# A change to a kernel

A Trainium2 kernel in raw Bass for eight cores. Each change is traced through the code before it is run; then its result is given, and at the end why.

## The inputs

From the reference program:

~~~python
D_MODEL = 2048
BATCH = 4
SEQ = 2048
DEPTH = 1
DEC_BATCH = 128
DEC_SEQ = 8
PAST_LEN = 8192
D_CONV = D_MODEL // 2
CONV_WIDTH = 3
HEAD_DIM = 64
N_HEADS = (D_MODEL // 2) // HEAD_DIM
N_KV_HEADS = N_HEADS // 4
GROUP = N_HEADS // N_KV_HEADS
D_ATTN = N_HEADS * HEAD_DIM
D_KV = N_KV_HEADS * HEAD_DIM
WINDOW = 128
NUM_BUCKETS = 32
MAX_DISTANCE = 128
D_FF = -(-8 * D_MODEL // (3 * 256)) * 256
EPS = 1e-6
SPLIT_SIZES = (D_CONV, D_CONV, D_CONV, D_ATTN, D_KV, D_KV, D_MODEL, D_MODEL)
D_IN_PROJ = 3 * D_CONV + D_ATTN + 2 * D_KV + 2 * D_MODEL
def setup_inputs(seed: int = 0) -> dict:
    key = jax.random.key(seed)
    ks = jax.random.split(key, 20)
    f32 = jnp.float32
    wc = min(WINDOW, PAST_LEN)
    def nrm(k, shape, scale):
        return jax.random.normal(k, shape, f32) * scale
    return {
        'x_prompt': nrm(ks[0], (BATCH, SEQ, D_MODEL), 1.0),
        'x_sample': nrm(ks[1], (DEC_BATCH, DEC_SEQ, D_MODEL), 1.0),
        'cache_k': nrm(ks[2], (DEPTH, DEC_BATCH, wc, N_KV_HEADS, HEAD_DIM), 1.0),
        'cache_v': nrm(ks[3], (DEPTH, DEC_BATCH, wc, N_KV_HEADS, HEAD_DIM), 1.0),
        'state_conv': nrm(ks[4], (DEPTH, DEC_BATCH, CONV_WIDTH - 1, D_CONV), 1.0),
        'rel_bias': nrm(ks[5], (NUM_BUCKETS, N_HEADS), 0.5),
        'w_in': nrm(ks[6], (DEPTH, D_MODEL, D_IN_PROJ), D_MODEL ** -0.5),
        'w_conv': nrm(ks[7], (DEPTH, CONV_WIDTH, D_CONV), CONV_WIDTH ** -0.5),
        'w_conv_out': nrm(ks[8], (DEPTH, D_CONV, D_MODEL), D_CONV ** -0.5),
        'sinks': nrm(ks[9], (DEPTH, N_HEADS), 0.5),
        'w_attn_out': nrm(ks[10], (DEPTH, D_ATTN, D_MODEL), D_ATTN ** -0.5),
        'w_o': nrm(ks[11], (DEPTH, D_MODEL, D_MODEL), D_MODEL ** -0.5),
        'g_mix': 1.0 + nrm(ks[12], (DEPTH, D_MODEL), 0.02),
        'g_ffn': 1.0 + nrm(ks[13], (DEPTH, D_MODEL), 0.02),
        'w_gate': nrm(ks[14], (DEPTH, D_MODEL, D_FF), D_MODEL ** -0.5),
        'w_up': nrm(ks[15], (DEPTH, D_MODEL, D_FF), D_MODEL ** -0.5),
        'w_down': nrm(ks[16], (DEPTH, D_FF, D_MODEL), D_FF ** -0.5),
        'g_final': 1.0 + nrm(ks[17], (D_MODEL,), 0.02),
    }
~~~

## The kernel

This version passes the check below. Parts that the changes do not touch are left out, as marked.

~~~python
import math
from contextlib import ExitStack
import numpy as np
import concourse.bass as bass
import concourse.mybir as mybir
from concourse.bass_utils import run_bass_kernel_spmd
F32 = mybir.dt.float32
BF16 = mybir.dt.bfloat16
AF = mybir.ActivationFunctionType
ALU = mybir.AluOpType
AX = mybir.AxisListType
D = 2048
DFF = 5632
DIN = 8704
NCORES = 8
# ... lines 16 to 18 left out
EXT = TR + 128
NSEQ = 16
EPS = 1e-6
NEG = -30000.0
KC = D // 128
NW = 6
# ... lines 25 to 41 left out
def build():
    nc = bass.Bass("TRN2", target_bir_lowering=False)
    def din(name, shape):
        return nc.dram_tensor(name, list(shape), F32, kind="ExternalInput").ap()
    def dout(name, shape):
        return nc.dram_tensor(name, list(shape), F32, kind="ExternalOutput").ap()
    x_ext = din("x_ext", [EXT, D])
# ... lines 49 to 51 left out
    w_in = din("w_in", [D, DIN])
# ... lines 53 to 59 left out
    g_mix = din("g_mix", [1, D])
    g_ffn = din("g_ffn", [1, D])
    g_fin = din("g_fin", [1, D])
    rel_ext = din("rel_ext", [33, 16])
# ... lines 64 to 67 left out
    ident_d = din("ident", [128, 128])
# ... lines 69 to 78 left out
    with stack:
        arena = stack.enter_context(nc.sbuf_tensor("arena", [128, SB_BYTES // 2], BF16))
        psum = stack.enter_context(nc.psum_tensor("psum", [128, 8, 512], F32))
        def sem(name):
            return stack.enter_context(nc.semaphore(name))
        def at(off, shape, dt):
            n = 4 if dt == F32 else 2
            for s in shape:
                n *= s
            assert off % 64 == 0 and off + n <= SB_BYTES, (off, shape)
            ap = arena[:, off // 2:(off + n) // 2]
            if dt == F32:
                ap = ap.bitcast(F32)
            if len(shape) == 2:
                ap = ap.rearrange("p (a b) -> p a b", a=shape[0])
            elif len(shape) == 3:
                ap = ap.rearrange("p (a b c) -> p a b c", a=shape[0], b=shape[1])
            return ap
        def bank(b):
            return psum[:, b, :]
        def bank16(b):
            return psum[:, b, :].bitcast(BF16)
        def bcast_rows(ap2d, n):
            return bass.AP(ap2d.tensor, ap2d.offset, [[0, n]] + [list(x) for x in ap2d.ap[1:]])
        g_bc = at(0, [D], F32)
        ident_f = at(8192, [128], F32)
        ident_b = at(8704, [128], BF16)
        sink_bc = at(8960, [16], F32)
        hsel = at(9024, [16], F32)
        hmask = at(9088, [1], F32)
        wcv = at(9152, [3, 8], F32)
        stat = at(9280, [64], F32)
        sink_col = at(9536, [1], F32)
        tmp16 = at(9600, [16], F32)
        bias_s = at(9664, [136], F32)
        rel = at(10240, [16], F32)
        tt = at(10304, [383], F32)
        tr = at(11840, [383], F32)
        W0 = 13824
        wslots = [at(W0 + i * 8192, [4096], BF16) for i in range(NW)]
        R0 = 63488
        def KB(x):
            return R0 + int(x * 1024)
        xnT = at(KB(0), [KC, EXT], BF16)
        qT = at(KB(40), [8, TR], BF16)
        aT = at(KB(58), [8, TR], BF16)
        kz = at(KB(76), [2, 2, EXT], BF16)
# ... lines 126 to 141 stand in the diff
        uo_p = at(L2 + 4800, [8, 2], F32)
        chal = at(L2 + 4864, [2], F32)
        uo_s = at(L2 + 4928, [8, 32], F32)
        scT = at(L2 + 5952, [8, 32], F32)
        csb = [at(L2 + 6976 + i * 2048, [512], F32) for i in range(2)]
        t1b = [at(L2 + 11072 + i * 2048, [512], F32) for i in range(2)]
        t2b = at(L2 + 15168, [512], F32)
        sct = at(KB(137), [1024], F32)
        cst_p = at(KB(137), [1024], F32)
        cst_s = at(KB(141), [1024], F32)
        kvo = [at(i * 2048, [512], F32) for i in range(2)]
        pn = at(4096, [NSEQ, 128], BF16)
        attnT = qT
        sbs = [at(KB(137) + i * 2048, [512], F32) for i in range(3)]
        pts = at(KB(143), [2, 2, 2 * 128], BF16).rearrange("p b u (k t) -> p b u k t", k=2)
        pbs = [at(10304 + i * 1024, [2, 256], BF16) for i in range(2)]
        pq = [at(12352 + i * 256, [128], BF16) for i in range(2)]
        hm_b = at(12864, [128], BF16)
        ptq = at(13120, [256], BF16)
        NVB = 10
        ckb = [at(W0 + q // 4 * 8192 + 6144 + q % 4 * 512, [256], BF16) for q in range(NSEQ)]
        vsb = [at(W0 + (4 + i // 2) * 8192 + 6144 + i % 2 * 1024, [2, 2, 128], BF16) for i in range(4)]
        vsb += [at(KB(96) + i * 1024, [2, 2, 128], BF16) for i in range(6)]
        kts = [at(KB(102) + i * 512, [2, 128], BF16) for i in range(2)]
        sbq = at(KB(103), [136], F32)
        mergedT = at(KB(76), [KC, TR], BF16)
        sg = [at(KB(112) + i * 2048, [512], F32) for i in range(4)]
        mm = [at(KB(120) + i * 2048, [512], F32) for i in range(4)]
        h_acc = at(KB(0), [9, D], F32)
        hnT = at(KB(76), [KC, TR], BF16)
        hn_b = [at(KB(112) + i * 4096, [D], BF16) for i in range(2)]
        hjunk = at(KB(120), [D], BF16)
        guT = [at(KB(112) + i * 9216, [4, TR], BF16) for i in range(2)]
        NSG = 4
        sgl = [at(KB(130) + i * 2048, [512], F32) for i in range(NSG)]
        yjunk = at(KB(138), [512], BF16)
# ... lines 178 to 184 stand in the diff
        loads += [(1, p_cb, (n // 2 + 1) * 3) for n in range(16)]
        loads += [(1 + n % 3 // 2, p_mg, (n // 3 + 1) * 24) for n in range(24)]
        loads += [(1, p_wo, (n // 2 + 1) * 9) for n in range(8)]
        PHASES = [("gu", 0)]
        for j in range(NJ - 2):
# ... lines 190 to 192 left out
        for kind, j in PHASES:
            if kind == "gu":
                W_GU[j] = len(loads)
                loads += [(1, p_gu, (j * 2 + n // 2 + 1) * 12) for n in range(4)]
            else:
                W_DN[j] = len(loads)
                loads += [(1, p_dn, j * 36 + (n + 1) * 18) for n in range(2)]
        landed = []
# ... lines 201 to 212 stand in the diff
        st_cst, st_kvo, st_win = sem("st_cst"), sem("st_kvo"), sem("st_win")
        p_l, v_t, v_m, a_e, v_r, v_n, p_t, a_p, p_o, a_o = (sem("at_" + n) for n in ("l", "t", "m", "e", "r", "n", "pt", "p", "po", "o"))
        ld_k, ld_v = sem("ld_k"), [sem(f"ld_v{i}") for i in range(NVB)]
        sp_b, sv_k, sv_t, sv_m, sv_p, sv_o, sa_e, sv_r, sv_n = (sem("sm_" + n) for n in ("b", "k", "t", "m", "p", "o", "e", "r", "n"))
        a_mg, v_mg = sem("a_mg"), sem("v_mg")
        h_in, v_wo = [sem(f"h_in{i}") for i in range(9)], sem("v_wo")
        c_g2, c_g3 = sem("c_g2"), sem("c_g3")
        m_sq, m_rs, m_xb, m_tp, m_ev0, m_ev1 = (sem("m_" + n) for n in ("sq", "rs", "xb", "tp", "ev0", "ev1"))
        a_gu, v_gu, v_dn = sem("a_gu"), sem("v_gu"), sem("v_dn")
        v_nr, v_mr, v_fr = sem("v_nr"), sem("v_mr"), sem("v_fr")
        f_sq, f_rs, f_y, st_y = sem("f_sq"), sem("f_rs"), sem("f_y"), [sem(f"st_y{i}") for i in range(4)]
        v_ns = sem("v_ns")
        NT2 = 36 * (NJ - 2)
        bank_read = []
        for kind, j in PHASES[:-2]:
            for n in range(12 if kind == "gu" else 36):
                if kind == "gu":
                    bank_read += [(a_gu, 12 * j + n + 1), (v_gu, 12 * j + n + 1)]
                else:
                    bank_read.append((v_dn, 36 * j + n + 1))
# ... lines 233 to 238 stand in the diff
            for x in (1, 2):
                main_read += [(a_cc, 3 * c + x + 1), (v_u, 3 * c + x + 1), (v_a, 3 * c + x + 1)]
        def cv_bank(c, r):
            return bank((24 + 7 * c + r) % 3)
        NQS, NCS = 35, 104
# ... lines 244 to 252 left out
        for kind, j in PHASES[:-1]:
            if kind == "gu":
                gate_bank += [(n + 2 * i) % 8 for i in range(12)]
                n += 24
            else:
                down_bank += [(n + i) % 8 for i in range(36)]
                n += 36
# ... lines 260 to 282 stand in the diff
            e.dma_start(out=vnp_out, in_=kvo[0][:, 256:512]).then_inc(st_kvo, 16)
            e.wait_ge(a_kvo, 2)
            for s in range(NSEQ):
                e.dma_start(out=ks_out[s, 120:128, :], in_=kvo[1][s * 8:(s + 1) * 8, 0:256]).then_inc(st_kvo, 16)
                e.dma_start(out=vs_out[s, 120:128, :], in_=kvo[1][s * 8:(s + 1) * 8, 256:512]).then_inc(st_kvo, 16)
# ... lines 288 to 294 left out
            for i in range(9):
                e.dma_start(out=h_acc[:, i, :], in_=x_ext[128 + i * 128:128 + (i + 1) * 128, :]).then_inc(h_in[i], 16)
            e.wait_ge(st_kvo, 16 * 34)
            e.dma_start(out=g_bc, in_=bcast_rows(g_ffn, 128)).then_inc(c_g2, 16)
            e.wait_ge(m_xb, 9)
            e.dma_start(out=g_bc, in_=bcast_rows(g_fin, 128)).then_inc(c_g3, 16)
# ... lines 301 to 314 left out
        def _(e):
            def slot(n):
                if n >= NW:
                    _, used, count = loads[n - NW]
                    e.wait_ge(used, count)
                return wslots[n % NW], w_in_sem[n % NW]
            def load(n, src, r0, nk, c0, ncols):
                t, s = slot(n)
                e.dma_start(out=t[:, 0:nk * ncols].rearrange("p (k n) -> p k n", k=nk),
                            in_=src[r0:r0 + nk * 128, c0:c0 + ncols].rearrange("(k p) n -> p k n", p=128)).then_inc(s, 16)
            def conv_load(c):
                for kh in range(2):
                    load(W_CONV + 2 * c + kh, w_in, kh * 1024, 8, CV0 + c * 384, 384)
            def cache_keys(q):
                e.dma_start(out=ckb[q], in_=ck[q]).then_inc(ld_k, 16)
            def cache_values(q):
                if q >= NVB:
                    e.wait_ge(sp_b, q - NVB + 5)
# ... lines 333 to 346 stand in the diff
                e.memset(pbs[i].rearrange("p u k -> p (u k)"), 0.0).then_inc(g_z, 1)
                e.memset(pq[i], 0.0).then_inc(g_z, 1)
            conv_load(0)
            conv_load(1)
            for q in range(NSEQ):
                cache_keys(q)
            conv_load(2)
            for i in range(4):
                e.memset(vsb[i].rearrange("p i u c -> p (i u c)"), 0.0).then_inc(g_z, 1)
            e.wait_ge(g_z, 12)
# ... lines 357 to 361 left out
            for i in range(4, NVB):
                e.memset(vsb[i].rearrange("p i u c -> p (i u c)"), 0.0).then_inc(g_z, 1)
            e.wait_ge(g_z, 8 + NVB)
# ... lines 365 to 381 left out
            for nb in range(4):
                load(W_O + 2 * nb, w_o, 0, 8, nb * 512, 512)
                load(W_O + 2 * nb + 1, w_o, 1024, 8, nb * 512, 512)
            for kind, j in PHASES:
                if kind == "gu":
                    for hp in range(2):
                        load(W_GU[j] + 2 * hp, w_g, 0, KC, j * 512 + hp * 256, 256)
                        load(W_GU[j] + 2 * hp + 1, w_u, 0, KC, j * 512 + hp * 256, 256)
                else:
                    for nh in range(2):
                        load(W_DN[j] + nh, w_d, j * 512, 4, nh * 1024, 1024)
        @block.tensor
        def _(e):
            def wait_load(n):
                e.wait_ge(w_in_sem[n % NW], landed[n])
            def wk(n, nk):
                return wslots[n % NW].rearrange("p (k n) -> p k n", k=nk)
            def group(out, pairs):
                last = len(pairs) - 1
# ... lines 401 to 467 stand in the diff
                if pos >= 3:
                    read, count = main_read[pos - 3]
                    e.wait_ge(read, count)
                pos += 1
                return bank((pos - 1) % 3)
            def half(out, pairs, h):
                for k in range(8 * h, 8 * h + 8):
                    l, r = pairs[k]
                    ins = e.matmul(out, lhsT=l, rhs=r, start=(k == 0), stop=(k == 15))
                return ins
            def q_pairs(m, g):
                r0, n = G3[g]
                w3 = wk(W_Q + m // 2, KC)
                return [(w3[:, k, m % 2 * 128:(m % 2 + 1) * 128], xnT[:, k, 128 + r0:128 + r0 + n]) for k in range(KC)]
            def c_pairs(c, j, e0, n):
                w = [wslots[(W_CONV + 2 * c + kh) % NW][:, 0:8 * 384].rearrange("p (k n) -> p k n", k=8) for kh in range(2)]
                return [(w[k // 8][:, k % 8, j * 128:(j + 1) * 128], xnT[:, k, e0:e0 + n]) for k in range(KC)]
            def queries(m, i):
                if i == 0 and m % 2 == 0:
                    wait_load(W_Q + m // 2)
                if i in (0, 2, 4):
                    queries.bank = main_bank()
                if i == 4:
                    group(queries.bank[:, 0:128], q_pairs(m, 2)).then_inc(p_q, 1)
                else:
                    ins = half(queries.bank, q_pairs(m, i // 2), i % 2)
                    if i % 2 == 1:
                        ins.then_inc(p_q, 1)
            def conv(c, i):
                if i == 0:
                    wait_load(W_CONV + 2 * c)
                    wait_load(W_CONV + 2 * c + 1)
                    bk = main_bank()
                    group(bk[:, 384:386], c_pairs(c, 1, 126, 2))
                    group(bk[:, 386:388], c_pairs(c, 2, 126, 2))
                    group(bk[:, 0:128], c_pairs(c, 1, 1152, 128))
                    group(bk[:, 128:256], c_pairs(c, 2, 1152, 128))
                    group(bk[:, 256:384], c_pairs(c, 0, 1152, 128)).then_inc(p_cb, 1)
# ... lines 506 to 509 left out
                ins = half(conv.bank, c_pairs(c, (1, 2, 0)[r], 128 + g * 512, 512), h)
                if h == 1:
                    ins.then_inc((p_cc, p_ch, p_cb)[r], 1)
            def logits(s):
                m, blk, i = att_pair(s)
# ... lines 515 to 520 stand in the diff
                if s >= 2:
                    e.wait_ge(v_t, s - 1)
                bk = bank(3 + s % 2).rearrange("p (u k) -> p u k", u=2)
                ins = e.matmul(bk[:, :, 1:256], lhsT=qT[:, m, blk * 128:(blk + 1) * 128], rhs=kz[:, i, :, blk * 128 + 1:blk * 128 + 256],
                               start=True, stop=(blk > 0))
                if blk == 0:
                    for u in range(2):
                        ins = e.matmul(bk[:, u, 1:128], lhsT=ident_b, rhs=hm_b[:, 0:127], start=False, stop=(u == 1))
                ins.then_inc(p_l, 1)
            def turn(s):
# ... lines 531 to 533 left out
                elif s == 0:
                    e.wait_ge(a_kvo, 2)
                    e.wait_ge(v_v, 10)
                for u in range(2):
                    for kk in range(2):
                        c0 = (s % 2) * 512 + (u * 2 + kk) * 128
                        ins = e.transpose(out=bank16(5)[:, c0:c0 + 128], in_=pbs[s % 2][:, u, kk * 128:(kk + 1) * 128], identity=ident_b)
                ins.then_inc(p_t, 1)
            def output(q):
# ... lines 543 to 545 left out
                for b2 in range(2):
                    m, blk, i = att_pair(2 * q + b2)
                    c0 = (q % 2) * 256 + b2 * 128
                    for n, (u, kk) in enumerate(((0, 0), (0, 1), (1, 0), (1, 1))):
                        ins = e.matmul(bank(6)[:, c0:c0 + 128], lhsT=vz[:, blk + kk, i, u, :], rhs=pts[:, b2, u, kk, :],
                                       start=(n == 0), stop=(n == 3))
                ins.then_inc(p_o, 1)
            def sample(v):
                if v == 0:
                    e.wait_ge(v_z, 2)
                    e.wait_ge(a_q, 32)
                    e.wait_ge(g_z, 8 + NVB)
# ... lines 558 to 567 left out
                if 0 <= q:
                    e.wait_ge(ld_v[q % NVB], 32 * (q // NVB + 1))
                    for i in range(2):
                        for u in range(2):
                            o = bank(7)[:, 392 + i * 32:424 + i * 32]
                            e.matmul(o, lhsT=vsb[q % NVB][:, i, u, :], rhs=q_cv(ptq[:, 0:128])[:, 4 * i:4 * i + 4, u, :], start=(u == 0), stop=False)
                            ins = e.matmul(o, lhsT=vz[:, 9, i, u, :], rhs=q_cv(ptq[:, 128:256])[:, 4 * i:4 * i + 4, u, :], start=False, stop=(u == 1))
                q = v - 3
                if 0 <= q < NSEQ:
                    e.wait_ge(sv_n, 2 * q + 2)
                    e.transpose(out=bank16(7)[:, 256:384], in_=pq[q % 2], identity=ident_b)
                    ins = e.transpose(out=bank16(7)[:, 384:512], in_=pn[:, q, :], identity=ident_b)
                q = v - 1
                if 0 <= q < NSEQ:
                    for i in range(2):
                        ins = e.matmul(bank(7)[:, 257:384], lhsT=qbd[:, q, i, :], rhs=kts[q % 2][:, i, 1:128], start=(i == 0), stop=(i == 1))
                    for i in range(2):
                        for u in range(2):
                            ins = e.matmul(bank(7)[:, 384:392], lhsT=qbd[:, q, i, :], rhs=kz[:, i, u, 1152 + q * 8:1160 + q * 8],
                                           start=(i + u == 0), stop=(i + u == 2))
                q = v
                if q < NSEQ:
                    for i in range(2):
                        ins = e.transpose(out=bank16(7)[:, i * 128:(i + 1) * 128], in_=ckb[q][:, i * 128:(i + 1) * 128], identity=ident_b)
# ... lines 592 to 612 left out
            for c in range(8):
                ins = e.transpose(out=bank(3 + c // 4)[0:2, (c % 4) * 128:(c % 4 + 1) * 128], in_=uo_p[:, c, :], identity=ident_f)
            ins.then_inc(p_st, 1)
            for c in range(8):
                ins = e.transpose(out=bank(5 + c // 4)[0:32, (c % 4) * 128:(c % 4 + 1) * 128], in_=uo_s[:, c, :], identity=ident_f)
# ... lines 618 to 659 left out
            for i in range(9):
# ... lines 661 to 664 left out
                for c in range(KC):
                    o = bank16((i % 2) * 2 + c // 8)[:, (c % 8) * 128:(c % 8 + 1) * 128]
                    ins = e.transpose(out=o, in_=hn_b[i % 2][:, c * 128:(c + 1) * 128], identity=ident_b)
                ins.then_inc(m_tp, 1)
# ... lines 669 to 671 left out
            def next_bank():
                nonlocal pos
                if pos >= 8:
                    read, count = bank_read[pos - 8]
                    e.wait_ge(read, count)
                pos += 1
                return bank((pos - 1) % 8)
            def gate_up(j):
                for mi in range(4):
                    n = W_GU[j] + 2 * (mi // 2)
                    ms = slice(mi % 2 * 128, (mi % 2 + 1) * 128)
                    for gi, (r0, w) in enumerate(G3):
                        for u in range(2):
                            if mi % 2 == 0 and gi == 0:
                                wait_load(n + u)
                            bk = next_bank()
                            group(bk[:, 0:w], [(wk(n + u, KC)[:, k, ms], hnT[:, k, r0:r0 + w]) for k in range(KC)]).then_inc(p_gu, 1)
# ... lines 689 to 693 left out
            for kind, j in PHASES[:-2]:
                if kind == "gu":
                    gate_up(j)
                else:
                    e.wait_ge(v_gu, 12 * (j + 1))
                    for nb in range(4):
                        if nb % 2 == 0:
                            wait_load(W_DN[j] + nb // 2)
                        for i in range(9):
                            group(next_bank(), list(zip(rows(j, i), wd(j, nb)))).then_inc(p_dn, 1)
# ... lines 704 to 706 left out
            for i in range(9):
                if i % 4 == 0:
                    e.wait_ge(v_gu, 12 * NJ - 2 + i // 4)
                for nb in range(4):
                    group(next_bank(), list(zip(rows(NJ - 2, i) + rows(NJ - 1, i), wd(NJ - 2, nb) + wd(NJ - 1, nb)))).then_inc(p_dn, 1)
# ... lines 712 to 740 stand in the diff
                if g < 2:
                    e.activation(out=qT[:, m, g * 512:(g + 1) * 512], in_=bk, func=AF.Identity, scale=0.125).then_inc(a_q, 1)
                    return
                for u in range(2):
                    ps = slice(u * 64, (u + 1) * 64)
                    e.activation(out=qbd[ps, :, m // 4, m * 16 + u * 8:m * 16 + u * 8 + 8], in_=v3(bk[ps, 0:128]),
                                 func=AF.Identity, scale=0.125).then_inc(a_q, 1)
            def conv(c, i):
# ... lines 749 to 752 left out
                if i in (1, 3, 9):
                    if n >= 2:
                        e.wait_ge(v_u, n - 1)
                    if x == 0:
                        e.wait_ge(p_cb, n + 1)
                        e.activation(out=csb[n % 2][:, 0:128], in_=cv_bank(c, 0)[:, 0:128], func=AF.Identity).then_inc(a_cc, 1)
                    else:
                        e.wait_ge(p_cc, 2 * c + x)
                        e.activation(out=csb[n % 2], in_=cv_bank(c, 3 * x - 2), func=AF.Identity).then_inc(a_cc, 1)
                else:
# ... lines 763 to 765 left out
                    if x == 0:
                        e.activation(out=v3(t1b[n % 2][:, 0:128]), in_=us[:, :, 0:8], func=AF.Identity, scale=wcv[:, 0, c:c + 1]).then_inc(a_t1, 1)
                    else:
                        e.activation(out=t1b[n % 2], in_=ubuf[:, off:off + 512], func=AF.Identity, scale=wcv[:, 0, c:c + 1]).then_inc(a_t1, 1)
            def weights(s):
                st = 32 + s % 3 * 4
                for u in range(2):
# ... lines 773 to 775 left out
                    e.activation(out=sb, in_=sb, func=AF.Exp, bias=stat[:, st + u:st + u + 1],
                                 accum_out=stat[:, st + 2 + u:st + 3 + u]).then_inc(a_e, 1)
            def turned(q):
# ... lines 779 to 781 left out
                e.activation(out=pts.rearrange("p b u k t -> p (b u k t)"), in_=bank16(5), func=AF.Identity).then_inc(a_p, 1)
            def output(r):
                e.wait_ge(p_o, 2 * r + 2)
                m, b0 = r // 2, r % 2 * 512
                e.activation(out=attnT[:, m, b0:b0 + 512], in_=bank(6), func=AF.Identity).then_inc(a_o, 1)
# ... lines 787 to 820 left out
            def square2(i):
# ... lines 822 to 824 left out
                e.activation(out=hjunk, in_=h_acc[:, i, :], func=AF.Square, accum_out=stat[:, 16 + i:17 + i]).then_inc(m_sq, 1)
                e.wait_ge(m_sq, i + 1)
                e.activation(out=stat[:, 16 + i:17 + i], in_=stat[:, 16 + i:17 + i], func=AF.Sqrt, scale=1.0 / D, bias=EPS).then_inc(m_rs, 1)
            def evict2(i):
                e.wait_ge(m_tp, i + 1)
                e.activation(out=hnT[:, 0:8, i * 128:(i + 1) * 128], in_=bank16((i % 2) * 2).rearrange("p (c t) -> p c t", c=8),
                             func=AF.Identity).then_inc(m_ev0, 1)
# ... lines 832 to 844 left out
            def sums(i):
                for nb in range(4):
# ... lines 847 to 849 left out
                    e.activation(out=yjunk, in_=h_acc[:, i, nb * 512:(nb + 1) * 512], func=AF.Square,
                                 accum_out=ysum[:, i, nb:nb + 1]).then_inc(f_sq, 1)
            def root(i):
                e.wait_ge(v_ns, i + 1)
                e.activation(out=stat[:, 54 + i:55 + i], in_=stat[:, 54 + i:55 + i], func=AF.Sqrt, scale=1.0 / D, bias=EPS).then_inc(f_rs, 1)
            for i in range(9):
                sums(i)
# ... lines 857 to 889 stand in the diff
            def scale(i):
# ... lines 891 to 942 stand in the diff
                ins = e.memset(bank(b).rearrange("p (u k) -> p u k", u=2)[:, :, 0:1], 0.0)
            ins.then_inc(v_z, 1)
            e.memset(bank(7)[:, 256:257], 0.0).then_inc(v_z, 1)
            def taps(n, c, u0, u1, u2, t1, t2):
                e.wait_ge(a_t1, n + 1)
                e.scalar_tensor_tensor(out=t2, in0=u1, scalar=wcv[:, 1, c:c + 1], in1=t1, op0=ALU.mult, op1=ALU.add).then_inc(v_s1, 1)
                e.wait_ge(v_s1, n + 1)
                e.scalar_tensor_tensor(out=t1, in0=u2, scalar=wcv[:, 2, c:c + 1], in1=t2, op0=ALU.mult, op1=ALU.add).then_inc(v_s2, 1)
            def conv(c, i):
                if i == 1:
                    n, bk = 3 * c, cv_bank(c, 0)
                    e.wait_ge(a_cc, n + 1)
                    e.tensor_copy(out=chal, in_=bk[:, 384:386]).then_inc(v_hal, 1)
                    e.tensor_copy(out=us[:, :, 0:2], in_=scT[:, c, :].rearrange("p (s j) -> p s j", j=2)).then_inc(v_hal, 1)
                    e.tensor_tensor(out=us[:, :, 2:10], in0=v3(csb[n % 2][:, 0:128]), in1=v3(bk[:, 128:256]), op=ALU.mult).then_inc(v_u, 1)
# ... lines 958 to 960 left out
                    e.tensor_tensor(out=ubuf[:, 0:2], in0=chal, in1=bk[:, 386:388], op=ALU.mult)
                elif i == 3:
                    n, bk = 3 * c, cv_bank(c, 0)
# ... lines 964 to 968 left out
                    e.tensor_tensor(out=aT[:, c, TP:TR], in0=t1b[n % 2][:, 0:128], in1=bk[:, 256:384], op=ALU.mult).then_inc(v_a, 1)
                elif i in (5, 11):
# ... lines 971 to 974 left out
                    e.tensor_tensor(out=ubuf[:, 2 + off:514 + off], in0=csb[n % 2], in1=cv_bank(c, 3 * x - 1), op=ALU.mult).then_inc(v_u, 1)
# ... lines 976 to 1142 left out
def host_inputs(x_prompt, x_sample, cache_k, cache_v, state_conv, rel_bias, w_in, w_conv, w_conv_out,
                sinks, w_attn_out, w_o, g_mix, g_ffn, w_gate, w_up, w_down, g_final, cores=range(NCORES)):
    f = lambda a: np.ascontiguousarray(np.asarray(a, dtype=np.float32))
    T, Trev = _bucket_tables()
    rel_ext = np.concatenate([f(rel_bias), np.full((1, 16), NEG, np.float32)], axis=0)
    hsel = np.zeros((128, 16), np.float32)
# ... lines 1149 to 1152 left out
    rel_ext = np.ascontiguousarray(rel_ext[:, perm])
# ... lines 1154 to 1168 left out
    for c in cores:
        b, half = c // 2, c % 2
        x_ext = np.zeros((EXT, D), np.float32)
# ... lines 1172 to 1215 left out
~~~

## The check

Each version is built for the chip and then run in the instruction-level simulator with its race detector on. The run must end, and the outputs must be finite and agree with the reference within bounds. A version can fail by a data race, a semaphore race, a deadlock, NaN or inf, wrong values, a read of memory that it has not written, or a refusal by the build. The simulator fills memory that was never written with NaN and refuses most reads of bytes that still belong to an earlier tile. The race detector takes semaphore waits and drains, with what follows from them, as order. Queue order serves between TensorE's matmuls and transposes, except in the row-tile case below; on another engine it does not order a compute instruction's write after an earlier compute instruction's read, whatever the distance. It also counts as data races, when nothing orders them, two engines on one PSUM bank and 32-partition quadrant, reads included; two matmuls from different row tiles of one tiling mode into one bank and quadrant; and two Pool instructions in which different Q7 cores both read or both write the same 16 partitions, the cores being counted from each operand's start partition. A wait on an engine's compute instruction covers its earlier compute instructions. Most reads of SBUF or PSUM bytes last written under another tensor's name are refused, padding included.

## Change 1, to the kernel above

~~~diff
--- before.py
+++ after.py
@@ -126,16 +126,17 @@
         vz = at(KB(86), [10, 2, 2 * 128], BF16).rearrange("p t i (u c) -> p t i u c", u=2)
         bias_p = at(KB(96), [16, 256], F32)
         qbd = at(KB(112), [NSEQ, 2, 128], BF16)
-        xt = [at(KB(112) + i * 8192, [D], F32) for i in range(3)]
-        xn_b = [at(KB(58) + i * 4096, [D], BF16) for i in range(2)]
-        xjunk = at(KB(66), [D], BF16)
-        tt_b = at(KB(70), [383], BF16)
-        tr_b = at(KB(70) + 768, [383], BF16)
-        rel_h = at(KB(70) + 1536, [16], BF16)
-        rel_l = at(KB(70) + 1600, [16], BF16)
-        rel_t = at(KB(70) + 1664, [16], F32)
-        lt_h = at(KB(70) + 1728, [8, 128], BF16)
-        lt_l = at(KB(70) + 3776, [8, 128], BF16)
+        NX = 6
+        xt = [at(KB(x), [D], F32) for x in (40, 48, 112, 120, 128, 136)]
+        xn_b = [at(KB(58) + i * 4096, [D], BF16) for i in range(3)]
+        xjunk = at(KB(70), [D], BF16)
+        tt_b = at(KB(56), [383], BF16)
+        tr_b = at(KB(56) + 768, [383], BF16)
+        rel_h = at(KB(56) + 1536, [16], BF16)
+        rel_l = at(KB(56) + 1600, [16], BF16)
+        rel_t = at(KB(56) + 1664, [16], F32)
+        lt_h = at(KB(74), [8, 128], BF16)
+        lt_l = at(W0 + 5 * 8192, [8, 128], BF16)
         L2 = KB(120)
         ubuf = at(L2, [TP + 2], F32)
         us = at(L2 + 4160, [NSEQ, 10], F32)
@@ -178,7 +179,7 @@
         ysum = at(KB(139), [9, 4], F32)
         yt = [at(KB(76) + i * 8192, [D], F32) for i in range(4)]
         K0, V0, Q0, CV0, GC0, GA0 = 0, 256, 512, 1536, 4608, 6656
-        W_K, W_V, W_Q, W_CONV, W_MRG, W_O = 0, 1, 2, 6, 22, 46
+        W_V, W_K, W_Q, W_CONV, W_MRG, W_O = 0, 1, 2, 6, 22, 46
         p_v, p_q, p_cb, p_mg, p_wo, p_gu, p_dn = (sem("p_" + n) for n in ("v", "q", "cb", "mg", "wo", "gu", "dn"))
         loads = [(1, p_v, 10)] * 2
         loads += [(1, p_q, (n + 1) * 6) for n in range(4)]
@@ -201,12 +202,12 @@
         for n, (k, _, _) in enumerate(loads):
             landed.append(16 * k + (landed[n - NW] if n >= NW else 0))
         w_in_sem = [sem(f"w_landed{i}") for i in range(NW)]
-        x_in = [sem(f"x_in{i}") for i in range(3)]
+        x_in = [sem(f"x_in{i}") for i in range(NX)]
         c_g, c_id, c_sk, c_hs, c_hm, c_tt, c_tr, c_rel = (sem("c_" + n) for n in ("g", "id", "sk", "hs", "hm", "tt", "tr", "rel"))
         c_wcv, c_sc = sem("c_wcv"), sem("c_sc")
         v_setup = sem("v_setup")
         n_sq, n_rs, n_xb, n_tp, n_ev0, n_ev1 = (sem("n_" + n) for n in ("sq", "rs", "xb", "tp", "ev0", "ev1"))
-        b_mm, b_cp = sem("b_mm"), sem("b_cp")
+        b_mm, b_cp, g_lt = sem("b_mm"), sem("b_cp"), sem("g_lt")
         p_st, v_st, p_k, a_k, v_k, v_v, a_kvo, a_q, v_z, g_z = (sem(n) for n in ("p_st", "v_st", "p_k", "a_k", "v_k", "v_v", "a_kvo", "a_q", "v_z", "g_z"))
         p_cc, p_ch, a_cc, a_t1, v_hal, v_u, v_s1, v_s2, v_a, v_uo = (sem("cv_" + n) for n in ("cc", "ch", "ac", "t1", "hal", "u", "s1", "s2", "a", "uo"))
         v_cst = sem("v_cst")
@@ -233,6 +234,14 @@
         bank_read += [(v_dn, NT2 + n + 1) for n in range(36)]
         G3 = [(0, 512), (512, 512), (1024, 128)]
         E3 = [(0, 512), (512, 512), (1024, 256)]
+        HEAD = {-1: [("b", r) for r in range(4)], 0: [("b", 4), ("b", 5)], 1: [("b", 6), ("b", 7), ("v", 0)],
+                2: [("b", 8), ("v", 1)], 3: [("v", 2)], 4: [("k", 0)], 5: [("k", 1)], 6: [("v", 3), ("v", 4)],
+                7: [("v", 5), ("v", 6)], 8: [("k", 2)], 9: [("k", 3), ("v", 7), ("k", 4), ("k", 5), ("v", 8), ("v", 9)]}
+        head_bank, head_read = {}, []
+        for i in range(-1, 10):
+            for kind, n in HEAD[i]:
+                head_bank[kind, n] = 4 + len(head_read) % 4
+                head_read.append({"b": [(b_cp, n + 1)], "v": [(v_v, n + 1)], "k": [(a_k, n + 1), (v_k, n + 1)]}[kind])
         main_read = [(a_q, 4 * m + d) for m in range(8) for d in (1, 2, 4)]
         for c in range(8):
             main_read.append((v_a, 3 * c + 1))
@@ -260,23 +269,27 @@
         block = stack.enter_context(nc.Block())
         @block.sync
         def _(e):
-            for i in range(2):
-                e.dma_start(out=xt[i], in_=x_ext[i * 128:(i + 1) * 128, :]).then_inc(x_in[i], 16)
-            e.dma_start(out=g_bc, in_=bcast_rows(g_mix, 128)).then_inc(c_g, 16)
-            e.dma_start(out=ident_f, in_=ident_d).then_inc(c_id, 16)
+            def x_load(i):
+                if i >= NX:
+                    e.wait_ge(n_xb, i - NX + 1)
+                e.dma_start(out=xt[i % NX], in_=x_ext[i * 128:(i + 1) * 128, :]).then_inc(x_in[i % NX], 16)
+            e.dma_start(out=rel[0:33], in_=rel_ext).then_inc(c_rel, 16)
             e.dma_start(out=tt[0:33], in_=ttab).then_inc(c_tt, 16)
             e.dma_start(out=tr[0:33], in_=trev).then_inc(c_tr, 16)
-            e.dma_start(out=rel[0:33], in_=rel_ext).then_inc(c_rel, 16)
+            x_load(0)
+            e.dma_start(out=ident_f, in_=ident_d).then_inc(c_id, 16)
             e.dma_start(out=sink_bc, in_=bcast_rows(sinks, 128)).then_inc(c_sk, 16)
+            e.dma_start(out=g_bc, in_=bcast_rows(g_mix, 128)).then_inc(c_g, 16)
+            x_load(1)
+            x_load(2)
             e.dma_start(out=hsel, in_=hsel_d).then_inc(c_hs, 16)
             e.dma_start(out=hmask, in_=hmask_d).then_inc(c_hm, 16)
-            for i in range(2, 10):
-                if i >= 3:
-                    e.wait_ge(n_xb, i - 2)
-                e.dma_start(out=xt[i % 3], in_=x_ext[i * 128:(i + 1) * 128, :]).then_inc(x_in[i % 3], 16)
+            for i in range(3, 10):
+                x_load(i)
             for j in range(3):
                 e.dma_start(out=wcv[:, j, :], in_=w_conv[j:j + 1, :].rearrange("o (c p) -> p (o c)", p=128),
                             allow_slow_non_contiguous=True).then_inc(c_wcv, 16)
+            e.wait_ge(n_xb, 6)
             e.dma_start(out=sct[0:32], in_=sc).then_inc(c_sc, 16)
             e.wait_ge(a_kvo, 1)
             e.dma_start(out=knp_out, in_=kvo[0][:, 0:256]).then_inc(st_kvo, 16)
@@ -333,14 +346,19 @@
                 for u in range(2):
                     e.dma_start(out=vsb[q % NVB][:, :, u, u * 64:(u + 1) * 64],
                                 in_=cv[q].rearrange("p (i u d) -> p i u d", i=2, u=2)[:, :, u, :]).then_inc(ld_v[q % NVB], 16)
+            load(W_V, w_in, 0, KC, V0, 256)
+            e.memset(lt_h[0:33], 0.0).then_inc(g_lt, 1)
+            e.memset(lt_l[0:33], 0.0).then_inc(g_lt, 1)
+            e.memset(vz.rearrange("p t i u c -> p (t i u c)"), 0.0).then_inc(g_z, 1)
+            e.memset(kz.rearrange("p i u t -> p (i u t)"), 0.0).then_inc(g_z, 1)
+            e.wait_ge(x_in[3], 16)
             load(W_K, w_in, 0, KC, K0, 256)
-            load(W_V, w_in, 0, KC, V0, 256)
+            e.wait_ge(x_in[9 % NX], 16 * 2)
+            e.wait_ge(b_mm, 9)
             for qp in range(4):
                 load(W_Q + qp, w_in, 0, KC, Q0 + qp * 256, 256)
-            e.memset(kz.rearrange("p i u t -> p (i u t)"), 0.0).then_inc(g_z, 1)
-            e.memset(vz.rearrange("p t i u c -> p (t i u c)"), 0.0).then_inc(g_z, 1)
             e.wait_ge(n_xb, 10)
-            e.wait_ge(v_setup, 28)
+            e.wait_ge(v_setup, 26)
             e.memset(qbd.rearrange("p s i r -> p (s i r)"), 0.0).then_inc(g_z, 1)
             e.memset(pn.rearrange("p s r -> p (s r)"), 0.0).then_inc(g_z, 1)
             for i in range(2):
@@ -401,67 +419,69 @@
                 for k, (l, r) in enumerate(pairs):
                     ins = e.matmul(out, lhsT=l, rhs=r, start=(k == 0), stop=(k == last))
                 return ins
-            def bias_chunk(r):
-                if r >= 4:
-                    e.wait_ge(b_cp, r - 3)
-                bk = bank(4 + r % 4)
+            head = 0
+            def bias_chunk(bk, r):
                 for sl in range(32):
                     s = r * 32 + sl
                     for j, rl_ in enumerate((rel_h, rel_l)):
                         ins = e.matmul(bk[:, sl * 16:(sl + 1) * 16], lhsT=tt_b[0:33, 255 - s:255 - s + 128],
                                        rhs=rl_[0:33, :], start=(j == 0), stop=(j == 1))
                 ins.then_inc(b_mm, 1)
-            def bias_sample():
-                e.wait_ge(b_cp, 5)
-                bk = bank(4)
+            def bias_sample(bk):
+                e.wait_ge(v_setup, 23)
                 for (c0, n, t0) in ((0, 128, 127), (128, 8, 255)):
                     for t_ in range(8):
                         for j, lt_ in enumerate((lt_h, lt_l)):
                             ins = e.matmul(bk[:, c0:c0 + n], lhsT=lt_[0:33, t_, :], rhs=tr_b[0:33, t0 - t_:t0 - t_ + n],
                                            start=(t_ == 0 and j == 0), stop=(t_ == 7 and j == 1))
                 ins.then_inc(b_mm, 1)
-            e.wait_ge(v_setup, 28)
-            for i in range(10):
-                e.wait_ge(n_xb, i + 1)
-                if i >= 2:
-                    e.wait_ge(n_ev0, i - 1)
-                    e.wait_ge(n_ev1, i - 1)
-                for c in range(KC):
-                    o = bank16((i % 2) * 2 + c // 8)[:, (c % 8) * 128:(c % 8 + 1) * 128]
-                    ins = e.transpose(out=o, in_=xn_b[i % 2][:, c * 128:(c + 1) * 128], identity=ident_b)
-                ins.then_inc(n_tp, 1)
-                if i < 8:
-                    bias_chunk(i)
-                elif i == 8:
-                    bias_sample()
-            e.wait_ge(n_ev0, 10)
-            e.wait_ge(n_ev1, 10)
-            e.wait_ge(b_cp, 9)
+            def head_work(kind, n):
+                nonlocal head
+                if head >= 4:
+                    for read, count in head_read[head - 4]:
+                        e.wait_ge(read, count)
+                head += 1
+                bk = bank(head_bank[kind, n])
+                if kind == "b":
+                    if n < 8:
+                        bias_chunk(bk, n)
+                    else:
+                        bias_sample(bk)
+                elif kind == "k":
+                    if n == 0:
+                        wait_load(W_K)
+                    e0, ne = E3[n // 2]
+                    e.wait_ge(n_ev0, (e0 + ne) // 128)
+                    e.wait_ge(n_ev1, (e0 + ne) // 128)
+                    group(bk[:, 0:ne], [(wk(W_K, KC)[:, k, n % 2 * 128:(n % 2 + 1) * 128], xnT[:, k, e0:e0 + ne]) for k in range(KC)]).then_inc(p_k, 1)
+                else:
+                    if n == 0:
+                        wait_load(W_V)
+                    e.wait_ge(n_ev0, n + 1)
+                    e.wait_ge(n_ev1, n + 1)
+                    if n >= 8:
+                        group(bk[:, 0:256], [(xnT[:, k, n * 128:(n + 1) * 128], wk(W_K, KC)[:, k, :]) for k in range(KC)])
+                    group(bk[:, 256:512], [(xnT[:, k, n * 128:(n + 1) * 128], wk(W_V, KC)[:, k, :]) for k in range(KC)]).then_inc(p_v, 1)
+            e.wait_ge(v_setup, 5)
+            for i in range(-1, 10):
+                if i >= 0:
+                    if i == 0:
+                        e.wait_ge(v_setup, 7)
+                    e.wait_ge(n_xb, i + 1)
+                    if i >= 2:
+                        e.wait_ge(n_ev0, i - 1)
+                        e.wait_ge(n_ev1, i - 1)
+                    for c in range(KC):
+                        o = bank16((i % 2) * 2 + c // 8)[:, (c % 8) * 128:(c % 8 + 1) * 128]
+                        ins = e.transpose(out=o, in_=xn_b[i % 3][:, c * 128:(c + 1) * 128], identity=ident_b)
+                    ins.then_inc(n_tp, 1)
+                for kind, n in HEAD[i]:
+                    head_work(kind, n)
             e.wait_ge(c_sc, 16)
             for c in range(8):
-                ins = e.transpose(out=bank(7)[:, c * 32:(c + 1) * 32], in_=sct[0:32, c * 128:(c + 1) * 128],
+                ins = e.transpose(out=bank(3)[:, c * 32:(c + 1) * 32], in_=sct[0:32, c * 128:(c + 1) * 128],
                                   identity=ident_f[0:32, 0:32])
             ins.then_inc(p_st, 1)
-            wait_load(W_K)
-            for i in range(2):
-                for g, (e0, n) in enumerate(E3):
-                    u = 3 * i + g
-                    if u >= 4:
-                        e.wait_ge(a_k, u - 3)
-                        e.wait_ge(v_k, u - 3)
-                    group(bank(3 + u % 4)[:, 0:n], [(wk(W_K, KC)[:, k, i * 128:(i + 1) * 128], xnT[:, k, e0:e0 + n]) for k in range(KC)]).then_inc(p_k, 1)
-            wait_load(W_V)
-            for i in range(10):
-                u = 6 + i
-                if u - 4 < 6:
-                    e.wait_ge(a_k, u - 3)
-                    e.wait_ge(v_k, u - 3)
-                else:
-                    e.wait_ge(v_v, u - 9)
-                bk = bank(3 + u % 4)
-                if i >= 8:
-                    group(bk[:, 0:256], [(xnT[:, k, i * 128:(i + 1) * 128], wk(W_K, KC)[:, k, :]) for k in range(KC)])
-                group(bk[:, 256:512], [(xnT[:, k, i * 128:(i + 1) * 128], wk(W_V, KC)[:, k, :]) for k in range(KC)]).then_inc(p_v, 1)
             pos = 0
             def main_bank():
                 nonlocal pos
@@ -515,6 +535,7 @@
                 if blk == 0:
                     e.wait_ge(a_q, 4 * m + 2)
                 if s == 0:
+                    e.wait_ge(v_setup, 26)
                     e.wait_ge(a_k, 6)
                     e.wait_ge(v_k, 6)
                     e.wait_ge(v_z, 1)
@@ -712,29 +733,35 @@
         @block.scalar
         def _(e):
             def square(i):
-                e.wait_ge(x_in[i % 3], 16 * (i // 3 + 1))
-                e.activation(out=xjunk, in_=xt[i % 3], func=AF.Square, accum_out=stat[:, i:i + 1]).then_inc(n_sq, 1)
+                e.wait_ge(x_in[i % NX], 16 * (i // NX + 1))
+                e.activation(out=xjunk, in_=xt[i % NX], func=AF.Square, accum_out=stat[:, i:i + 1]).then_inc(n_sq, 1)
                 e.wait_ge(n_sq, i + 1)
                 e.activation(out=stat[:, i:i + 1], in_=stat[:, i:i + 1], func=AF.Sqrt, scale=1.0 / D, bias=EPS).then_inc(n_rs, 1)
             def evict(i):
                 e.wait_ge(n_tp, i + 1)
                 e.activation(out=xnT[:, 0:8, i * 128:(i + 1) * 128], in_=bank16((i % 2) * 2).rearrange("p (c t) -> p c t", c=8),
                              func=AF.Identity).then_inc(n_ev0, 1)
+            def head_read_out(kind, n):
+                if kind == "k":
+                    e0, ne = E3[n // 2]
+                    if n == 0:
+                        e.wait_ge(g_z, 2)
+                    e.wait_ge(p_k, n + 1)
+                    e.activation(out=kz[0:64, n % 2, 0, e0:e0 + ne], in_=bank(head_bank["k", n])[0:64, 0:ne], func=AF.Identity).then_inc(a_k, 1)
+                elif kind == "v" and n >= 8:
+                    e.wait_ge(n_xb, 10)
+                    e.wait_ge(p_v, n + 1)
+                    e.activation(out=kvo[n - 8], in_=bank(head_bank["v", n]), func=AF.Identity).then_inc(a_kvo, 1)
+            e.wait_ge(c_rel, 16)
+            e.activation(out=xjunk[0:33, 0:16], in_=rel[0:33], func=AF.Square)
             square(0)
             for i in range(11):
                 if i + 1 < 10:
                     square(i + 1)
                 if i >= 1:
                     evict(i - 1)
-            e.wait_ge(g_z, 1)
-            e.wait_ge(n_xb, 10)
-            for u in range(6):
-                e0, n = E3[u % 3]
-                e.wait_ge(p_k, u + 1)
-                e.activation(out=kz[0:64, u // 3, 0, e0:e0 + n], in_=bank(3 + u % 4)[0:64, 0:n], func=AF.Identity).then_inc(a_k, 1)
-            for i in (8, 9):
-                e.wait_ge(p_v, i + 1)
-                e.activation(out=kvo[i - 8], in_=bank(3 + (6 + i) % 4), func=AF.Identity).then_inc(a_kvo, 1)
+                    for kind, n in HEAD[i - 1]:
+                        head_read_out(kind, n)
             def queries(m, g):
                 bk = bank((3 * m + g) % 3)
                 e.wait_ge(p_q, 3 * m + g + 1)
@@ -857,33 +884,32 @@
                 root(i)
         @block.vector
         def _(e):
-            e.wait_ge(c_id, 16)
-            e.tensor_copy(out=ident_b, in_=ident_f).then_inc(v_setup, 1)
-            e.wait_ge(c_sk, 16)
-            e.wait_ge(c_hs, 16)
-            e.tensor_tensor(out=tmp16, in0=sink_bc, in1=hsel, op=ALU.mult).then_inc(v_setup, 1)
+            e.wait_ge(c_rel, 16)
+            e.tensor_copy(out=rel_h[0:33], in_=rel[0:33]).then_inc(v_setup, 1)
+            e.wait_ge(v_setup, 1)
+            e.tensor_copy(out=rel_t[0:33], in_=rel_h[0:33]).then_inc(v_setup, 1)
             e.wait_ge(v_setup, 2)
-            e.tensor_reduce(out=sink_col, in_=tmp16, axis=AX.X, op=ALU.add).then_inc(v_setup, 1)
+            e.tensor_tensor(out=rel_t[0:33], in0=rel[0:33], in1=rel_t[0:33], op=ALU.subtract).then_inc(v_setup, 1)
+            e.wait_ge(v_setup, 3)
+            e.tensor_copy(out=rel_l[0:33], in_=rel_t[0:33]).then_inc(v_setup, 1)
             e.wait_ge(c_tt, 16)
             e.tensor_copy(out=tt_b[0:33], in_=tt[0:33]).then_inc(v_setup, 1)
             e.wait_ge(c_tr, 16)
             e.tensor_copy(out=tr_b[0:33], in_=tr[0:33]).then_inc(v_setup, 1)
-            e.wait_ge(c_rel, 16)
-            e.tensor_copy(out=rel_h[0:33], in_=rel[0:33]).then_inc(v_setup, 1)
-            e.wait_ge(v_setup, 6)
-            e.tensor_copy(out=rel_t[0:33], in_=rel_h[0:33]).then_inc(v_setup, 1)
-            e.wait_ge(v_setup, 7)
-            e.tensor_tensor(out=rel_t[0:33], in0=rel[0:33], in1=rel_t[0:33], op=ALU.subtract).then_inc(v_setup, 1)
-            e.wait_ge(v_setup, 8)
-            e.tensor_copy(out=rel_l[0:33], in_=rel_t[0:33]).then_inc(v_setup, 1)
-            e.memset(lt_h[0:33], 0.0).then_inc(v_setup, 1)
-            e.memset(lt_l[0:33], 0.0).then_inc(v_setup, 1)
-            e.wait_ge(v_setup, 11)
+            e.wait_ge(c_id, 16)
+            e.tensor_copy(out=ident_b, in_=ident_f).then_inc(v_setup, 1)
+            e.wait_ge(g_lt, 2)
+            e.wait_ge(v_setup, 4)
             for lt_, rl_ in ((lt_h, rel_h), (lt_l, rel_l)):
                 for t_ in range(8):
                     e.tensor_copy(out=lt_[0:33, t_, :].rearrange("p (h t) -> p h t", t=8)[:, :, t_], in_=rl_[0:33, :]).then_inc(v_setup, 1)
-            e.wait_ge(c_hm, 16)
-            e.tensor_scalar(out=hm_b, in0=ident_f, scalar1=0.0, scalar2=hmask[:, 0:1], op0=ALU.mult, op1=ALU.add).then_inc(v_setup, 1)
+            def setup_rest():
+                e.wait_ge(c_hs, 16)
+                e.tensor_tensor(out=tmp16, in0=sink_bc, in1=hsel, op=ALU.mult).then_inc(v_setup, 1)
+                e.wait_ge(v_setup, 24)
+                e.tensor_reduce(out=sink_col, in_=tmp16, axis=AX.X, op=ALU.add).then_inc(v_setup, 1)
+                e.wait_ge(c_hm, 16)
+                e.tensor_scalar(out=hm_b, in0=ident_f, scalar1=0.0, scalar2=hmask[:, 0:1], op0=ALU.mult, op1=ALU.add).then_inc(v_setup, 1)
             def root(i):
                 e.wait_ge(n_rs, i + 1)
                 e.reciprocal(out=stat[:, i:i + 1], in_=stat[:, i:i + 1]).then_inc(v_nr, 1)
@@ -891,52 +917,65 @@
                 if i == 0:
                     e.wait_ge(c_g, 16)
                 e.wait_ge(v_nr, i + 1)
-                if i >= 2:
-                    e.wait_ge(n_tp, i - 1)
-                e.scalar_tensor_tensor(out=xn_b[i % 2], in0=xt[i % 3], scalar=stat[:, i:i + 1], in1=g_bc, op0=ALU.mult, op1=ALU.mult).then_inc(n_xb, 1)
+                if i >= 3:
+                    e.wait_ge(n_tp, i - 2)
+                e.scalar_tensor_tensor(out=xn_b[i % 3], in0=xt[i % NX], scalar=stat[:, i:i + 1], in1=g_bc, op0=ALU.mult, op1=ALU.mult).then_inc(n_xb, 1)
             def evict(i):
                 e.wait_ge(n_tp, i + 1)
                 e.tensor_copy(out=xnT[:, 8:16, i * 128:(i + 1) * 128],
                               in_=bank16((i % 2) * 2 + 1).rearrange("p (c t) -> p c t", c=8)).then_inc(n_ev1, 1)
             def bias_rows(r):
                 e.wait_ge(b_mm, r + 1)
-                bk = bank(4 + r % 4).rearrange("p (s h) -> p h s", h=16)
+                bk = bank(head_bank["b", r]).rearrange("p (s h) -> p h s", h=16)
                 if r == 0:
+                    e.wait_ge(c_sk, 16)
                     e.tensor_copy(out=bias_p[:, :, 0], in_=sink_bc)
                     e.tensor_copy(out=bias_p[:, :, 1:32], in_=bk[:, :, 1:32]).then_inc(b_cp, 1)
                 else:
                     e.tensor_copy(out=bias_p[:, :, r * 32:r * 32 + 32], in_=bk).then_inc(b_cp, 1)
             def bias_sample():
                 e.wait_ge(b_mm, 9)
-                e.tensor_copy(out=bias_s[:, 1:136], in_=bank(4)[:, 1:136])
+                e.tensor_copy(out=bias_s[:, 1:136], in_=bank(head_bank["b", 8])[:, 1:136])
+                e.wait_ge(v_setup, 25)
                 e.tensor_copy(out=bias_s[:, 0:1], in_=sink_col).then_inc(b_cp, 1)
-            root(0)
+            def head_read_out(kind, n):
+                if kind == "b":
+                    if n < 8:
+                        bias_rows(n)
+                    else:
+                        bias_sample()
+                    return
+                bk = bank(head_bank[kind, n])
+                if kind == "k":
+                    e0, ne = E3[n // 2]
+                    if n == 0:
+                        e.wait_ge(g_z, 2)
+                    e.wait_ge(p_k, n + 1)
+                    e.tensor_copy(out=kz[64:128, n % 2, 1, e0:e0 + ne], in_=bk[64:128, 0:ne]).then_inc(v_k, 1)
+                    return
+                if n == 0:
+                    e.wait_ge(g_z, 1)
+                e.wait_ge(p_v, n + 1)
+                if n >= 8:
+                    e.wait_ge(a_kvo, n - 7)
+                for h in range(2):
+                    ins = e.tensor_copy(out=vz[:, n, :, h, h * 64:(h + 1) * 64],
+                                        in_=bk[:, 256:512].rearrange("p (i u d) -> p i u d", i=2, u=2)[:, :, h, :])
+                ins.then_inc(v_v, 1)
+            head_read_out("b", 0)
             for i in range(11):
                 if i < 10:
+                    root(i)
                     scale(i)
-                if i + 1 < 10:
-                    root(i + 1)
-                if i < 8:
-                    bias_rows(i)
-                elif i == 8:
-                    bias_sample()
                 if i >= 1:
                     evict(i - 1)
+                if i == 1:
+                    setup_rest()
+                for kind, n in HEAD[i - 1]:
+                    if (kind, n) != ("b", 0):
+                        head_read_out(kind, n)
             e.wait_ge(p_st, 1)
-            e.tensor_copy(out=scT, in_=bank(7)[:, 0:256].rearrange("p (c j) -> p c j", c=8)).then_inc(v_st, 1)
-            e.wait_ge(g_z, 2)
-            for u in range(6):
-                e0, n = E3[u % 3]
-                e.wait_ge(p_k, u + 1)
-                e.tensor_copy(out=kz[64:128, u // 3, 1, e0:e0 + n], in_=bank(3 + u % 4)[64:128, 0:n]).then_inc(v_k, 1)
-            for i in range(10):
-                e.wait_ge(p_v, i + 1)
-                if i >= 8:
-                    e.wait_ge(a_kvo, i - 7)
-                for h in range(2):
-                    ins = e.tensor_copy(out=vz[:, i, :, h, h * 64:(h + 1) * 64],
-                                        in_=bank(3 + (6 + i) % 4)[:, 256:512].rearrange("p (i u d) -> p i u d", i=2, u=2)[:, :, h, :])
-                ins.then_inc(v_v, 1)
+            e.tensor_copy(out=scT, in_=bank(3)[:, 0:256].rearrange("p (c j) -> p c j", c=8)).then_inc(v_st, 1)
             e.wait_ge(v_v, 10)
             e.wait_ge(v_st, 1)
             for b in (3, 4):
~~~

### Trace

1. Hunks in order.
- Buffers: `NX = 6` xt slots at KB 40, 48, 112, 120, 128, 136; three `xn_b` at 58, 62, 66; `xjunk` 70; `tt_b`..`rel_t` at 56; `lt_h` 74; `lt_l` in weight slot 5.
- `W_V, W_K` swap to 0, 1; six `x_in`; new `g_lt`.
- `HEAD`, `head_bank`, `head_read` interleave bias, K and V over banks 4 to 7.
- Sync: new load order, and `sct` waits `n_xb` 6.
- Pool: lt, vz and kz memsets, then throttled loads; `v_setup` 28 becomes 26.
- PE: `head_work`; the `sct` transposes use bank 3; `logits` waits `v_setup` 26.
- Scalar: read-out of K and V inside the loop, and a first `activation(out=xjunk[0:33, 0:16], ...)`.
- Vector: setup reordered, `setup_rest`, read-outs in the loop.

2. Do the buffers fit? xnT is 40 KiB (KB 0 to 40), qT 18 (40 to 58), aT 18 (58 to 76), kz 76 to 86, vz 86 to 96, bias_p 96 to 112. xt 0 and 1 end at 56; the small setup tiles end near 57.7; xn_b ends at 70, xjunk at 74, lt_h at 76. xt 2 to 5 fill 112 to 144, and `pts` already reaches 145. No live pair overlaps during the head.

3. Later tenants of those bytes. `sct` (137 to 141) lies in xt[5], used only for tile 5; `e.wait_ge(n_xb, 6)` comes after scale(5), and the square precedes it through n_rs. `qbd` over xt[2] waits `n_xb` 10. `scT` over xt[3] follows p_st, which follows n_xb 10. qT over xt[0], xt[1] and the setup tiles follows p_q, after PE's last bias matmul. `lt_l` in slot 5 is overwritten by load 5 (`W_Q + 3`), which waits `b_mm` 9, the increment of `bias_sample`. All are ordered.

4. `hm_b` (12864) lies in `tr` (11840 to 13372). Vector reads tr for increment 6, then writes hm_b. On Vector a queue position is no order, but `e.wait_ge(v_setup, 24)` in `setup_rest` stands between. Pool's pbs and pq memsets wait 26.

5. v_setup count: rel_h 1, rel_t 2, subtract 3, rel_l 4, tt_b 5, tr_b 6, ident_b 7, lt 8 to 23, tmp16 24, sink_col 25, hm_b 26. PE waits 5 for b0, 7 for transposes, 23 for `bias_sample`. Each matches. lt copies wait `g_lt` 2, covering Pool's memsets.

6. Head banks: b0..b3 on 4..7; b4 4, b5 5, b6 6, b7 7, v0 4, b8 5, v1 6, v2 7, k0 4, k1 5, v3 6, v4 7, v5 4, v6 5, k2 6, k3 7, v7 4, k4 5, k5 6, v8 7, v9 4. Each entry waits for the readers of the entry four back. For example k1 (13) waits b_cp 9 of b8, and k5 (22) waits a_k and v_k 3 of k2. K readers touch partitions 0 to 63 and 64 to 127, different quadrants. V 8 and 9 are read by Scalar first; Vector waits `a_kvo` 1 and 2.

7. Can it deadlock? First trip: Vector takes b0 before the loop, needing PE's b0, released by v_setup 5, and the sink load's `c_sk`, which waits for nothing. At i=0 it runs scale(0), then b1..b3; PE's b4, b5 need b_cp 1 and 2. Middle, PE i=4: k0 needs n_ev 4, given by evict(3) in both readers' trip 4, before their HEAD[3]. Last: k4 needs n_ev 10, given by evict(9) in trip 10, ahead of HEAD[9] on both engines; v9 waits v_v 8 of v7, read after k3. x_load(9) waits n_xb 4; Pool's `x_in[3]` 32 follows it. Every awaited item is earlier on its own queue. No cycle.

8. Does Pool's `x_in[3]` wait of 16 mix increments? Tile 9's load is issued after n_xb 4, so tile 3's full 16 has always landed first. Sound.

9. Weight slots: loads 0 and 1 both release on p_v 10. W_K's readers (k0..k5, v8, v9) all precede or are that tenth increment. wait_load(W_K) comes at k0, before v8.

10. Bank 3 for `sct`: its last writer is tile 9's transpose, read by Vector's evict(9); PE's k4 waited n_ev1 10. Vector copies out after p_st and memsets banks 3 and 4 after v_st 1 and v_v 10. Turn's waits (a_kvo 2, v_v 10) cover bank 5. `ident_f` reaches PE through v_setup 7.

11. xn_b in thirds: scale(3) writes slot 0 after `n_tp` 1; scale(9) slot 0 after n_tp 7, tile 6. Right.

12. The added Scalar instruction and its neighbour: `e.activation(out=xjunk[0:33, 0:16], in_=rel[0:33], func=AF.Square)` carries no increment. Next is `square(0)`, whose only wait is `x_in[0]` 16, then `e.activation(out=xjunk, ...)`. Both write partitions 0 to 32, columns 0 to 15 of xjunk. Is there order between the writes? x_load(0) on sync waits for nothing from Scalar, and `n_sq` is first raised by square(0) itself. No semaphore or drain joins the pair.

13. Do later squares share this? square(1) follows square(0)'s `e.wait_ge(n_sq, 1)`, so those writes to xjunk are ordered by a wait. The old lt memset-then-copy on Vector also had its `e.wait_ge(v_setup, 11)`. The skill's PSUM page calls the ScalarE queue strict FIFO, but the check takes waits and drains as order and among compute instructions grants queue order to TensorE pairs only; on another engine even a write after a read is not ordered. For a write after a write on Scalar nothing printed grants order.

14. Values: the first activation's results are junk, rel squared is finite (9e8 at most), and rel[0:33] was loaded under c_rel. No harm beyond the order question.

15. Weighing: the rearranged head, buffers and counters hold together; the riskiest of these, lt_l in slot 5, is closed by the `b_mm` 9 wait. One gap remains: two unordered writes of xjunk by Scalar at the very start, present on every schedule. The forecast is a data race report there, with the doubt that the detector may accept in-order writes of one engine.

Verdict before the run: it fails with a data race (chance of passing: 45 in 100).

### Result

The version failed with a data race.

~~~text
RaceCondition: Single-core race (core 0)
WRITE(arena) without proper synchronization with prior op WRITE(arena) which is Activation instruction #1, but this WRITE is only synchronized with Activation instructions through #0.
Prior Instruction I-14349 : ACT Activation out=[dt.bfloat16@arena_set+67584:[[106240, 33], [1, 16]]] in=[dt.float32@arena_set+2560:[[53120, 33], [1, 16]], 0, 1, 0] func=ActivationFunctionType.Square 
Current Instruction I-14351 : ACT Activation out=[dt.bfloat16@arena_set+67584:[[106240, 128], [1, 2048]], dt.float32@arena_set+2320:[[53120, 128], [1, 1]]] in=[dt.float32@arena_set+26112:[[53120, 128], [1, 2048]], 0, 1, 0] func=ActivationFunctionType.Square  update:S[n_sq]++1
~~~

## Trying a fix

Step 12 found this. The message's prior, I-14349, is the added warm-up Square over 33 partitions and 16 columns of `xjunk`; the current, I-14351, is `square(0)`, synchronized only through #0. The scratch must go where the next writer already waits; `xn_b[2]` qualifies without another semaphore.

~~~diff
--- before.py
+++ after.py
@@ -754,5 +754,5 @@
                     e.activation(out=kvo[n - 8], in_=bank(head_bank["v", n]), func=AF.Identity).then_inc(a_kvo, 1)
             e.wait_ge(c_rel, 16)
-            e.activation(out=xjunk[0:33, 0:16], in_=rel[0:33], func=AF.Square)
+            e.activation(out=xn_b[2][0:33, 0:16], in_=rel[0:33], func=AF.Square)
             square(0)
             for i in range(11):
~~~

The first square becomes the first writer of `xjunk`. The bytes of `xn_b[2]` are next written by Vector's `scale(2)`, after `root(2)` waits `n_rs` 3, an increment of a later Scalar instruction that covers the warm-up. PE reads them only after `n_xb` 3. No count or space total changes. The remaining risk is a second fault in the rearranged head or in left-out lines that the early report hid; the printed waits and bank readers recount cleanly. Chance of passing: 87 in 100.

The patched version passed the check.

The run confirms that moving the warm-up output to `xn_b[2]` closes the race, and the check found no second fault behind it. It was not run on a chip. The patch cures: the overlapping pair is gone, no wait is added, and nothing of the change is given up. "The scratch must go where the next writer already waits" is too strong: an increment on the warm-up and a Scalar wait before `square(0)` would also order the writes in `xjunk`.

## Why change 1 failed

The deciding rule comes from the check's text: waits and drains make order, and among compute instructions queue order serves only TensorE's matmuls and transposes, the row-tile case apart. Before the change the squares alone wrote `xjunk`, each after its predecessor's `e.wait_ge(n_sq, i + 1)`.

Only the checker objects. Every printed use of `xjunk` is a write, and the value kept goes to `stat` through `accum_out`, so either order leaves the same results. The PSUM page also calls ScalarE's queue strict FIFO, which alone would not settle landing order. No run on a chip is shown.

The trace in hindsight. The forecast before the run was right, and step 12 decided it; step 13 rightly separated the later squares. The result settles the doubt left in step 15, whether "the detector may accept in-order writes of one engine": on Scalar it does not. The counts recheck: `v_setup` 26, `b_mm` 9, the 25 head entries on banks 4 to 7, and `n_tp` 7 before scale(9). The patched version keeps those lines and passed, which supports steps 3, 5, 6 and 11 in the simulator.

To carry over. When a change adds an instruction that writes a scratch buffer on an engine other than TensorE, find the waits or the drain that order it before the next write of those bytes, on the same engine or on another, even if nothing reads them.
